# A change to a kernel

A Trainium2 kernel in raw Bass. Each change is traced through the code before it is run; then its result is given, and at the end why.

## The inputs

From the reference program:

~~~python
D_MODEL = 1024
BATCH = 1
SEQ = 512
DEPTH = 1
DEC_BATCH = 8
DEC_SEQ = 8
PAST_LEN = 1024
PAGE_SIZE = 128
GLA_HEADS = 4
GLA_DK = 64
GLA_DV = 128
GLA_GATE_RANK = 16
GLA_TAU = 16.0
GLA_CHUNK = 64
NSA_HEADS = 8
NSA_KV_HEADS = 2
NSA_GROUP = NSA_HEADS // NSA_KV_HEADS
NSA_HD = 64
CMP_LEN = 32
CMP_STRIDE = 16
SEL_BLOCK = 64
N_SEL = 8
WINDOW = 512
NSA_QBLOCK = 128
N_EXPERTS = 32
TOP_K = 4
D_EXPERT = 1024
SWIGLU_LIMIT = 7.0
SWIGLU_ALPHA = 1.702
MOE_BLOCK = 128
RMS_EPS = 1e-6
NEG_INF = -1e30
FORCE_SCORE = 1e4
GLA_QK_WIDTH = GLA_HEADS * GLA_DK
GLA_WIDTH = GLA_HEADS * GLA_DV
NSA_WIDTH = NSA_HEADS * NSA_HD
NSA_KV_WIDTH = 2 * NSA_KV_HEADS * NSA_HD
IN_SPLITS = (GLA_QK_WIDTH, GLA_QK_WIDTH, GLA_WIDTH, GLA_WIDTH, GLA_GATE_RANK,
             NSA_WIDTH, NSA_KV_WIDTH, NSA_KV_WIDTH, NSA_KV_WIDTH, 3 * NSA_HEADS)
D_IN = sum(IN_SPLITS)
MIX_WIDTH = GLA_WIDTH + NSA_WIDTH
kernel_name = "hymba_gla_nsa_moe_adaln_step"
~~~

The reference program's inputs, by name, type and shape:

~~~text
x_prompt: float32 [1, 512, 1024]
x_sample: float32 [8, 8, 1024]
c_prompt: float32 [1, 1024]
c_sample: float32 [8, 1024]
cache_cmp: float32 [1, 80, 128, 2, 2, 64]
cache_sel: float32 [1, 80, 128, 2, 2, 64]
state_win: float32 [1, 8, 512, 2, 2, 64]
state_gla: float32 [1, 8, 4, 64, 128]
page_table: int32 [8, 8]
w_ada: float32 [1, 1024, 6144]
b_ada: float32 [1, 6144]
g_mix: float32 [1, 1024]
g_ffn: float32 [1, 1024]
w_in: float32 [1, 1024, 2856]
w_a2: float32 [1, 16, 256]
b_a: float32 [1, 256]
g_gla: float32 [1, 128]
phi_pe: float32 [1, 2, 32, 64]
phi_w: float32 [1, 2, 2048, 64]
w_out: float32 [1, 1024, 1024]
w_router: float32 [1, 1024, 32]
b_router: float32 [1, 32]
w_gate: float32 [1, 32, 1024, 1024]
b_gate: float32 [1, 32, 1024]
w_up: float32 [1, 32, 1024, 1024]
b_up: float32 [1, 32, 1024]
w_down: float32 [1, 32, 1024, 1024]
b_down: float32 [1, 32, 1024]
g_final: float32 [1024]
~~~

## The kernel

This version passes the check below. Parts that the changes do not touch are left out, as marked.

~~~python
from contextlib import ExitStack
import numpy as np
import concourse.bass as bass
from concourse import mybir
F32 = mybir.dt.float32
F32R = mybir.dt.float32r
BF16 = mybir.dt.bfloat16
I32 = mybir.dt.int32
U32 = mybir.dt.uint32
ALU = mybir.AluOpType
ACT = mybir.ActivationFunctionType
AX = mybir.AxisListType
P = 128
# ... lines 14 to 16 left out
NSEQ, TS = 8, 8
# ... lines 18 to 20 left out
ST = NT - 1
PAST, PAGE = 1024, 128
GH, DK, DV, GRANK, CHUNK = 4, 64, 128, 16, 64
KVH, GRP, HD = 2, 4, 64
# ... lines 25 to 37 left out
DIN = C_NG + 3 * KVH * GRP
# ... lines 39 to 44 left out
def constants():
    p = np.arange(P)[:, None]
    cols, parts, at = {}, [], 0
    def put(name, a):
        nonlocal at
        full = np.zeros((P, a.shape[1]), np.float32)
        full[:a.shape[0]] = a
        cols[name] = (at, a.shape[1])
        parts.append(full)
        at += a.shape[1]
    c = np.arange(P)[None, :]
    put("ident", (p == c).astype(np.float32))
# ... lines 57 to 64 left out
    n_a = at
# ... lines 66 to 70 left out
    put("new_keys", np.concatenate([np.where((tok // TS == 2 * i + b2) & (tok % TS <= t8), 0, NEG)
                                    for i in range(NSEQ // 2)], 1))
    put("win_old", np.where(np.arange(TS)[None, :] > t8, 0, NEG))
    blk = np.arange(NCMP_P)[None, :]
    put("cmp_p", np.concatenate([np.where(blk * GAPS + 2 * GAPS - 1 <= t * P + p, 0, NEG)
                                 for t in range(SEQ // P) for _ in range(KVH)], 1))
    put("seq_of", (p // TS == np.arange(NSEQ)[None, :]).astype(np.float32))
    n_b = at - n_a
    pos = np.arange(NTOK)[None, :]
    put("scan", np.broadcast_to(np.where(pos < SEQ, pos % CHUNK != 0, pos % TS != 0), (P, NTOK)).astype(np.float32))
    return cols, np.ascontiguousarray(np.concatenate(parts, 1), np.float32), n_a, n_b
CONST_COLS, CONST_ARRAY, N_CONST_A, N_CONST_B = constants()
class Core:
    def __init__(self, nc, ctx, io):
        self.nc, self.ctx, self.io = nc, ctx, io
        self.arena_at = (nc.sbuf_base + 31) // 32 * 32
        self.arena = ctx.enter_context(nc.sbuf_tensor("arena", [P, ARENA], F32))
        self.psum = ctx.enter_context(nc.psum_tensor("banks", [P, 8, 512], F32))
        self.top = 0
        self.sems, self.carried = [], []
    def sem(self, name, carry=False):
        s = self.nc.alloc_semaphore(name=name)
        (self.carried if carry else self.sems).append(s)
        return s
    def stage_done(self):
        self.nc.clear_and_free_semaphores(self.sems)
        self.sems, self.carried = self.carried, []
        self.nc.all_engine_barrier()
    def named(self, name, at, words):
        return self.nc.alloc_sbuf_tensor_at(name, [P, words], F32, offset=self.arena_at + 4 * at)
    def take(self, words):
        at = self.top
        self.top += (words + 7) // 8 * 8
        return self.arena[:, at:at + words]
    def const(self, name):
        at, n = CONST_COLS[name]
        return self.consts[:, at:at + n]
class Stack:
    def __init__(self, core, at, end, tensor=None):
        self.tensor, self.at, self.end = core.arena if tensor is None else tensor, at, end
    def take(self, words):
        at = self.at
        self.at += (words + 7) // 8 * 8
        assert self.at <= self.end, (self.at, self.end)
        return self.tensor[:, at:at + words]
def linker(engine, sem):
    count = [0]
    def link(ins):
        count[0] += 1
        ins.then_inc(sem, 1)
        engine.wait_ge(sem, count[0])
    return link
# ... lines 123 to 128 stand in the diff
    ident = core.const("ident")
    own = Stack(core, core.z0, ARENA)
    CH = KT * CW
    landing, low, high = (core.named(name, own.at + at * CH, n * CH)
                          for name, at, n in (("w_in_landing", 0, 3), ("w_in_low", 0, 3), ("w_in_high", 3, 2)))
    own.take(3 * CH)
    early = [core.arena[:, own.at + i * 4 * D:own.at + (i + 1) * 4 * D].rearrange("p (k n) -> p k n", k=2) for i in range(4)]
    own.take(2 * CH)
    hTh, hTl = (core.named(name, own.at + i * KT * NTOK, KT * NTOK).rearrange("p (k n) -> p k n", k=KT)
                for i, name in enumerate(("hT_high", "hT_low")))
    own.take(2 * KT * NTOK)
    tmp = own.take(2 * D).rearrange("p (a n) -> p a n", a=2)
    scT = own.take(KT * 9).rearrange("p (k n) -> p k n", k=KT)
    shiftT, scaleT = (core.named(name, own.at + i * KT * 9, KT * 9).rearrange("p (k n) -> p k n", k=KT)
                      for i, name in enumerate(("shift_columns", "scale_columns")))
    own.take(2 * KT * 9)
    gT, stat = own.take(KT), own.take(2 * NT)
    pr = core.proj_flat
    c9, cexp, junk = pr[0:9, 0:D], pr[0:9, D:2 * D], pr[:, 2 * D:3 * D]
    hT = core.named("hT_full", core.pf + 3 * D, KT * NTOK).rearrange("p (k n) -> p k n", k=KT)
    late = [core.arena[:, i * 2 * D:(i + 1) * 2 * D] for i in range(2)]
    wflat = [landing[:, i * CH:(i + 1) * CH] for i in range(3)]
    wchunk = [w.rearrange("p (k n) -> p k n", k=KT) for w in wflat]
    wlow_flat = [low[:, i * CH:(i + 1) * CH] for i in range(3)]
    whigh_flat = [high[:, i * CH:(i + 1) * CH] for i in range(2)]
    wlow, whigh = ([w.rearrange("p (k n) -> p k n", k=KT) for w in flat] for flat in (wlow_flat, whigh_flat))
    w_ada = io["w_ada"].rearrange("a (p k) n -> (a p) k n", k=KT)
    w_in = io["w_in"].rearrange("a (p k) n -> (a p) k n", k=KT)
    STEPS = NCH * NT
    LATE = 2 * KT
    place_of = {NT + 3 * q // 2: q for q in range(LATE)}
    step_of = {q: i for i, q in place_of.items()}
    C_PS, ADA, XT = 0, 1, 4
    s_const, s_c, s_x, s_b, s_g = (core.sem(n) for n in ("const_in", "c_in", "x_in", "b_ada_in", "g_mix_in"))
    s_early = [core.sem(f"ada_early_in{i}") for i in range(4)]
    s_late = [core.sem(f"ada_late_in{i}") for i in range(2)]
    s_win = [core.sem(f"win_in{i}") for i in range(3)]
    s_lateused = core.sem("ada_late_used")
    s_cexp, s_silu, s_cT, s_scT = (core.sem(n) for n in ("c_exp", "c_silu", "cT_ps", "scT_ready"))
    s_mod, s_modcp, s_modT, s_scaled = (core.sem(n) for n in ("mod_ps", "mod_ready", "modT_ps", "modT_ready"))
    s_one, s_rstd, s_xn, s_xT, s_xTa, s_xTd = (core.sem(n) for n in ("sumsq_filled", "rstd_ready", "x_normed", "normedT_ps", "normedT_by_act", "normedT_by_dve"))
    s_full, s_hh, s_hl = (core.sem(n) for n in ("modulated", "modulated_rounded", "modulated_split"))
    s_pj, s_pja, s_pjd = (core.sem(n) for n in ("proj_ps", "proj_by_act", "proj_by_dve"))
    s_wh, s_wl = core.sem("w_in_rounded"), core.sem("w_in_split")
    s_wh0, s_wl0 = core.sem("first_w_in_rounded"), core.sem("first_w_in_split")
    s_dve, s_act = core.sem("dve_p1"), core.sem("act_p1")
    core.s_const = s_const
    core.mod_d = nc.dram_tensor("modulation", [9, 6 * D], F32).ap()
    core.s_modout = core.sem("mod_out", carry=True)
    with nc.Block() as block:
        @block.sync
        def _(sp):
# ... lines 181 to 193 left out
            sp.dma_start(core.consts, io["consts"][:, 0:N_CONST_A + N_CONST_B]).then_inc(s_const, 16)
# ... lines 195 to 220 left out
        def _(act):
# ... lines 222 to 229 left out
            link(act.activation(stat[:, NT:2 * NT], stat[:, 0:NT], ACT.Ln, scale=1.0 / D, bias=core.const("eps")))
# ... lines 231 to 256 left out
        def _(dve):
# ... lines 258 to 266 left out
            def columns(t):
# ... lines 268 to 270 left out
            for t, (t0, n) in enumerate(TILES):
# ... lines 272 to 275 left out
                if t >= 1:
                    columns(t - 1)
            columns(NT - 1)
# ... lines 279 to 338 left out
        def _(pe):
# ... lines 340 to 342 left out
            for kt in range(KT):
                last = pe.transpose(ps[:, C_PS, kt * 9:kt * 9 + 9], cv[:, kt, :], ident[0:9, 0:9])
            last.then_inc(s_cT, 1)
            for t, (t0, n) in enumerate(TILES):
# ... lines 347 to 351 left out
                for kt in range(KT):
                    last = pe.transpose(ps[:, XT + 2 * (t % 2) + kt // 4, (kt % 4) * n:(kt % 4) * n + n], xv[:, kt, :],
                                        ident[0:n, 0:n])
# ... lines 355 to 368 left out
            for n in range(4):
# ... lines 370 to 372 left out
                for kt in range(KT):
                    last = pe.matmul(ps[64 * (n % 2):64 * (n % 2) + 64, XT + n, kt * 9:kt * 9 + 9], mv[:, kt, :],
                                     ident[rows, 32 * n:32 * n + 9], start=True, stop=True)
# ... lines 376 to 407 left out
def gla(core):
    nc, io, ps = core.nc, core.io, core.psum
    proj, feat, mix = core.proj, core.feat, core.mix
    ident = core.const("ident")
    own = Stack(core, core.z0, core.z1 - 2 * DV - NSEQ * 2 * DV)
    CH = SEQ // CHUNK
# ... lines 414 to 428 left out
    maskp = core.const("gla_p").bitcast(I32)
    masks = core.const("gla_s").bitcast(I32)
# ... lines 431 to 441 left out
    core.s_kvout = core.sem("kv_stored", carry=True)
    core.n_kvout = 0
    def queries(bank, t0, n, h, e):
        q = ps[64 * e:64 * e + 64, bank, :].rearrange("p (i n) -> p i n", i=4)
        return feat[64 * h:64 * h + 64, QN + e:QN + GRP:2, t0:t0 + n], q[:, 2 * h:2 * h + 2, 0:n]
    KEYS = [(4, 0, 0), (4, 1, 0), (6, 0, 1), (6, 1, 1), (5, 0, 2)]
    def keys_at(t):
        bank, i, _ = KEYS[t]
        return ps[:, bank, 256 * i:256 * i + 256].rearrange("p (j n) -> p j n", j=2)
    def att_at(t, e):
        bank, i = (e + 2 * (t // 2), t % 2) if t < ST else (4 + e, 0)
        n = TILES[t][1]
        return ps[0:n, bank, 256 * i:256 * i + 2 * n].rearrange("p (j n) -> p j n", j=2)
    def kt_at(t):
        bank, i = (6 + t // 2, t % 2) if t < ST else (4, 0)
        return ps[0:TILES[t][1], bank, 256 * i:256 * i + 256]
    def update_at(c):
        bank = (6 if c < CH // 2 else 0) + c % 2
        i = c % (CH // 2) // 2
        return ps[:, bank, 256 * i:256 * i + 256].rearrange("p (j v) -> p j v", j=2)
    def update_b_at(b):
        bank = (6 if b < NSEQ // 2 else 0) + b % (NSEQ // 2) // 2
        return ps[:, bank, 256 * (b % 2):256 * (b % 2) + 256].rearrange("p (j v) -> p j v", j=2)
    def out_at(t, e):
        bank, i = (2 + 2 * (t // 2) + e, t % 2) if t < ST else (4 + e, 0)
        return ps[0:TILES[t][1], bank, 256 * i:256 * i + 256].rearrange("p (j v) -> p j v", j=2)
    half = [slice(0, 64), slice(64, 128)]
    with nc.Block() as block:
        @block.sync
        def _(sp):
# ... lines 472 to 475 left out
            sp.dma_start(scan, io["consts"][:, N_CONST_A + N_CONST_B:]).then_inc(s_in, 16)
# ... lines 477 to 521 left out
        def _(pe):
            for t, (t0, n) in enumerate(TILES):
                at = ps[0:GRANK, 6, t0:t0 + n] if t < ST else ps[0:GRANK, 7, 0:n]
                pe.transpose(at, proj[0:n, t, C_GA:C_GA + GRANK], ident[0:n, 0:n]).then_inc(s_ga, 1)
            def features(t):
# ... lines 527 to 530 left out
                for i in range(4):
                    last = pe.transpose(ps[:, 2 * (t % 2), i * P:i * P + n], pj[:, C_NQ + i * P:C_NQ + (i + 1) * P],
                                        ident[0:n, 0:n])
# ... lines 534 to 536 left out
                for i, c in enumerate((C_KS, C_KW, C_GQ, C_GQ + P)):
                    last = pe.transpose(ps[:, 2 * (t % 2) + 1, i * P:i * P + n], pj[:, c:c + P], ident[0:n, 0:n])
# ... lines 539 to 541 left out
                for j in range(2):
                    last = pe.transpose(keys_at(t)[:, j, 0:n], pj[:, C_GK + j * P:C_GK + (j + 1) * P], ident[0:n, 0:n])
# ... lines 544 to 557 left out
            for t in (ST, 0, 1, 2, 3):
                t0, n = TILES[t]
                for j in range(2):
                    last = pe.transpose(kt_at(t)[:, j * P:(j + 1) * P], kend[:, j, t0:t0 + n], ident)
# ... lines 562 to 640 left out
        def _(act):
# ... lines 642 to 654 left out
            act.activation(e1, e1, ACT.Ln, bias=core.const("one")).then_inc(s_l, 1)
# ... lines 656 to 673 left out
            for b in range(NSEQ):
                last = act.activation(kb[0:64, b, :], kt[0:64, ST, :], ACT.Copy, scale=core.const("seq_of")[0:64, b:b + 1])
# ... lines 676 to 687 left out
        def _(dve):
# ... lines 689 to 694 left out
            def move_keys(t0, n, count):
                bank = KEYS[t0][0]
                dve.wait_ge(s_fc, count)
                if n == 2:
                    dst = feat[:, GKF:GKF + 2, t0 * P:(t0 + 2) * P].rearrange("p j (t n) -> p t j n", t=2)
                    dve.tensor_copy(dst, ps[:, bank, :].rearrange("p (t j n) -> p t j n", t=2, j=2)).then_inc(s_fcd, 1)
# ... lines 701 to 800 left out
            for i in range(2):
                bank = (6, 0)[i]
                dve.wait_ge(s_ub, i + 1)
                s = ss[:, 4 * i:4 * i + 4]
                u = ps[:, bank:bank + 2, :].rearrange("p a (b j v) -> p (a b) j v", b=2, j=2)
# ... lines 806 to 809 left out
NTILE = NSEQ * PAST // (2 * PAGE)
# ... lines 811 to 813 left out
    core.phi = own.take(2 * GAPS * P).rearrange("p (c l n) -> p c l n", c=2, l=GAPS)
    early = own.take(SLOTS // 2 * 512).rearrange("p (u n) -> p u n", u=SLOTS // 2)
    core.pages = [early[:, i, :] for i in range(SLOTS // 2)]
    core.pe_in = own.take(P)
    core.page_no = own.take(64).bitcast(I32)
    core.r4 = own.take(2 * GH * NT).rearrange("p (a t h) -> p a t h", a=2, t=NT)
    core.s_phi, core.s_pageno = (core.sem(n, carry=True) for n in ("phi_in", "page_numbers_in"))
    core.s_page = [[core.sem(f"page_in{i}_{u}", carry=True) for u in range(2)] for i in range(SLOTS)]
# ... lines 822 to 828 left out
def compress(core):
    nc, io, ps = core.nc, core.io, core.psum
    proj, ident = core.proj, core.const("ident")
    own = Stack(core, core.z0, core.z1)
    NB = NCMP_S
    core.kc = own.take((NSEQ + 1) * NB).rearrange("p (s n) -> p s n", n=NB)
    core.vc = own.take((NSEQ + 1) * P).rearrange("p (s n) -> p s n", n=P)
    kc, vc = core.kc, core.vc
    core.z_att = own.at
    phi, pe_in = core.phi, core.pe_in
    late = own.take(SLOTS // 2 * 512).rearrange("p (u n) -> p u n", u=SLOTS // 2)
    core.pages = pages = core.pages + [late[:, i, :] for i in range(SLOTS // 2)]
    HALF = NSEQ // 2
# ... lines 842 to 852 left out
    LAST = number[("v", HALF)]
# ... lines 854 to 857 left out
    def evacuate(eng, n, copy):
# ... lines 859 to 865 left out
        if kind == "tile":
# ... lines 867 to 869 left out
            at = (i % (NTILE // 2)) * n0
            return copy(kvT[:, :, at:at + n0, :], src.rearrange("p (c n l) -> p c n l", c=2, l=GAPS))
# ... lines 872 to 878 left out
    with nc.Block() as block:
        @block.sync
        def _(sp):
            for i0 in range(SLOTS // 2, NTILE, 4):
                for i, page in page_numbers(core, sp, 0, range(i0, i0 + 4)):
                    if i >= SLOTS:
                        sp.wait_ge(s_tr, number[("tile", i - SLOTS)] + 1)
                    load_page(core, sp, 0, i, page)
            sp.wait_ge(core.s_kvout, core.n_kvout)
            sp.wait_ge(core.s_state_out, 32)
        @block.gpsimd
        def _(pool):
            for i0 in range(SLOTS // 2, NTILE, 4):
                for i, page in page_numbers(core, pool, 1, range(i0, i0 + 4)):
                    if i >= SLOTS:
                        pool.wait_ge(s_tr, number[("tile", i - SLOTS)] + 1)
                    load_page(core, pool, 1, i, page)
        @block.tensor
        def _(pe):
            def turn(n):
                kind, i = ROUNDS[n]
                if n >= 4:
                    evacuated(pe, n - 4)
                out = ps[:, n % 4, :]
                if kind == "prompt":
                    for t in range(ST):
                        last = pe.transpose(out[:, t * P:(t + 1) * P], proj[:, t, C_KC + i * P:C_KC + (i + 1) * P], ident)
                elif kind == "pe":
                    pe.wait_ge(core.s_phi, 160)
                    last = pe.transpose(out[:, 0:2 * CL], pe_in[0:2 * CL, :], ident[0:2 * CL, 0:2 * CL])
                elif kind == "tile":
                    for u in range(2):
                        pe.wait_ge(core.s_page[i % SLOTS][u], 16 * (i // SLOTS + 1))
                        for c in range(2):
                            last = pe.transpose(out[:, c * 256 + u * P:c * 256 + (u + 1) * P],
                                                pages[i % SLOTS][:, 256 * u + c * P:256 * u + (c + 1) * P], ident)
                else:
                    pe.wait_ge(s_vt, {0: 1, NSEQ: 2, HALF: 3}[i])
                    seqs, nb = (1, NCMP_P) if i == NSEQ else (HALF, NCMP_S)
                    for s in range(seqs):
                        last = pe.transpose(out[0:nb, s * P:(s + 1) * P], vT[:, i + s, 0:nb], ident)
                last.then_inc(s_tr, 1)
            def accumulate(half, upto):
                pe.wait_ge(s_tra, (upto + 1) // 2)
                pe.wait_ge(s_trd, upto // 2)
                for c in range(2):
                    for l in range(GAPS):
                        for h in range(KVH):
                            if half == 1 and l == 0:
                                pe.wait_ge(s_whole, 2 * c + h + 1)
                            rows = slice(64 * h, 64 * h + 64)
                            last = pe.matmul(ps[:, 4 + 2 * c + h, 0:subs(half)], phi[rows, c, l, :],
                                             kvT[rows, c, 0:subs(half), l],
                                             start=(l == 0), stop=(l == GAPS - 1))
# ... lines 933 to 944 stand in the diff
                return act.activation(o, s, ACT.Copy)
            def move_half(half):
                n = subs(half)
                for g in range(4):
                    c, h = divmod(g, 2)
                    act.wait_ge(s_acc, 4 * half + g + 1)
                    if half == 1:
                        act.wait_ge(s_whole, 4)
                    to, of = slice(64 * h, 64 * h + 64), slice(64 * (1 - h), 64 * (1 - h) + 64)
                    act.activation(part[to, c, 0:n], ps[of, 4 + g, 0:n], ACT.Copy).then_inc(s_part, 1)
            def finish(half):
                for c, dst in enumerate((kc, vT)):
                    act.wait_ge(s_whole, 4 * half + 2 * c + 2)
                    if half == 0 and c == 0:
                        act.wait_ge(s_whole, 4)
                    pe_bias = whole[:, 0, c, SUB_PE:SUB_PE + 1]
                    out = dst[:, HALF * half:HALF * (half + 1), 0:NCMP_S]
                    blocks = whole[:, half, c, 0:HALF * SUBS].rearrange("p (s n) -> p s n", n=SUBS)[:, :, 0:NCMP_S]
                    act.activation(out, blocks, ACT.Identity, bias=pe_bias).then_inc(s_vt if c else s_kc, 1)
                    if half == 0:
                        act.activation(dst[:, NSEQ, 0:NCMP_P], whole[:, 0, c, SUB_P:SUB_P + NCMP_P], ACT.Identity,
                                       bias=pe_bias).then_inc(s_vt if c else s_kc, 1)
            for n in range(0, FIRST, 2):
                evacuate(act, n, copy).then_inc(s_tra, 1)
                if n == 6:
                    rs = r4[:, 1].rearrange("p t h -> p (t h)")
                    act.wait_ge(s_ssq, 1)
                    act.activation(rs, r4[:, 0].rearrange("p t h -> p (t h)"), ACT.Ln, scale=1.0 / DV, bias=core.const("eps")
                                   ).then_inc(s_ln, 1)
                    act.wait_ge(s_ln, 1)
                    act.activation(rs, rs, ACT.Exp, scale=-0.5).then_inc(s_rs, 1)
            move_half(0)
            finish(0)
            for n in range(FIRST + FIRST % 2, LAST, 2):
                evacuate(act, n, copy).then_inc(s_tra, 1)
            move_half(1)
            finish(1)
            if LAST % 2 == 0:
                evacuate(act, LAST, copy).then_inc(s_tra, 1)
        @block.vector
        def _(dve):
            def add_halves(half):
                n = subs(half)
                for g in range(4):
                    c, h = divmod(g, 2)
                    dve.wait_ge(s_part, 4 * half + g + 1)
                    rows = slice(64 * h, 64 * h + 64)
                    dve.tensor_tensor(whole[rows, half, c, 0:n - 1], ps[rows, 4 + g, h:n - 1 + h],
                                      part[rows, c, 1 - h:n - h], ALU.add).then_inc(s_whole, 1)
            def finish_mix(t):
                n = TILES[t][1]
                o = mix[0:n, t, 0:512]
# ... lines 997 to 1013 left out
            for n in range(FIRST + 1 - FIRST % 2, LAST, 2):
                evacuate(dve, n, dve.tensor_copy).then_inc(s_trd, 1)
            add_halves(1)
            if LAST % 2 == 1:
                evacuate(dve, LAST, dve.tensor_copy).then_inc(s_trd, 1)
# ... lines 1019 to 1021 left out
    core.z_past = core.z1 - 4 * PAST // PAGE * 256 - 64
    top = Stack(core, core.z_past, core.z1)
    core.table = top.take(64).bitcast(I32)
    core.sel = top.take(4 * PAST // PAGE * 256).rearrange("p (u k n) -> p u k n", u=4, k=PAST // PAGE)
    core.win = core.proj[:, 0:ST, 0:SEQ // P * 256].rearrange("p u (k n) -> p u k n", k=SEQ // P)
    core.s_table = core.sem("table2_in", carry=True)
    more = core.feat.rearrange("p i n -> p (i n)")[:, GQF * NTOK:GQF * NTOK + 2 * SEQ // P * 256]
    core.more_win = more.rearrange("p (u k n) -> p u k n", u=2, k=SEQ // P)
    core.s_sel = [core.sem(f"sel_in{i}", carry=True) for i in range(HELD)]
    core.s_win = [core.sem(f"old_win_in{i}", carry=True) for i in range(HELD)]
# ... lines 1032 to 1049 left out
def prompt_attention(core):
    nc, io, ps = core.nc, core.io, core.psum
    proj, feat, mix, ident, kc, vc = core.proj, core.feat, core.mix, core.const("ident"), core.kc, core.vc
    past_buffers(core)
    own = Stack(core, core.z_att, core.z_past)
    core.gates = own.take(NT * 24).rearrange("p (t n) -> p t n", t=NT)
    core.identb = own.take(P // 2).bitcast(BF16)
    core.maskb = own.take((P + 256 + 8 + 8 * NCMP_P) // 2).bitcast(BF16)
    core.z_samp = own.at
# ... lines 1059 to 1070 left out
    NU = (SEQ // P) * GRP
    SC = HD ** -0.5
    NR = 5
    BACK, TURN, OUT, CMP = 4, 5, 7, 3 * P
# ... lines 1075 to 1079 left out
    s_o, s_oc, s_back, s_ou = (core.sem(n) for n in ("poT_ps", "poT_copied", "po_ps", "po_used"))
    s_dve = core.sem("dve_p4")
    def keys_of(u):
        return (u // GRP + 1) * P
# ... lines 1084 to 1096 left out
    with nc.Block() as block:
# ... lines 1098 to 1113 left out
        def _(act):
# ... lines 1115 to 1118 left out
            def exp_cmp(u):
                act.wait_ge(s_mc, u + 1)
                for h in range(KVH):
                    last = act.activation(pc[:, u % 2, h, :], ps[:, BACK, CMP + h * NCMP_P:CMP + (h + 1) * NCMP_P], ACT.Exp,
# ... lines 1123 to 1132 left out
            def copy_out(u):
                act.wait_ge(s_o, u + 1)
                copy(oT, ps[:, OUT, 0:3 * P].rearrange("p (b n) -> p b n", b=3)).then_inc(s_oc, 1)
# ... lines 1136 to 1149 left out
        def _(dve):
# ... lines 1151 to 1155 left out
            dve.tensor_copy(identb, ident)
            at = 0
            for name in ("causal", "new_keys", "win_old", "cmp_p"):
                m = core.const(name)
                dve.tensor_copy(maskb[:, at:at + m.shape[1]], m)
                at += m.shape[1]
            for h in range(2):
                here, there = slice(64 * h, 64 * h + 64), slice(64 * (1 - h), 64 * (1 - h) + 64)
                dve.tensor_copy(identx[here], ident[there])
                last = dve.tensor_copy(causalx[here], core.const("causal")[there])
# ... lines 1166 to 1168 left out
            def max_cmp(u):
# ... lines 1170 to 1173 left out
                link(dve.tensor_reduce(m, ps[:, BACK, CMP:CMP + KVH * NCMP_P].rearrange("p (h n) -> p h n", h=KVH), AX.X, ALU.max))
# ... lines 1175 to 1182 left out
            def factors(u):
                t, g = divmod(u, GRP)
# ... lines 1185 to 1189 left out
                gv = gates[:, t, :].rearrange("p (h g b) -> p b h g", h=KVH, g=GRP)[:, :, :, g]
                cv = c.rearrange("p (b h) -> p b h", h=KVH)
                link(dve.tensor_tensor(cv, cv, gv, ALU.mult))
            def finish(u):
                t, g = divmod(u, GRP)
# ... lines 1195 to 1198 left out
                dst = mix[:, t, 512:1024].rearrange("p (h g d) -> p g h d", h=KVH, g=GRP)[:, g]
# ... lines 1200 to 1220 left out
        def _(pe):
            cmp_at = P + 256 + 8
            def query(u, rows=slice(0, P)):
                t, g = divmod(u, GRP)
                return feat[rows, QN + g, t * P:(t + 1) * P]
            def score_cmp(u):
                t = u // GRP
# ... lines 1228 to 1231 left out
                out = ps[:, BACK, CMP:CMP + KVH * NCMP_P]
                pe.matmul(out, query(u), kzc, start=True, stop=False)
                pe.matmul(out, identb, maskb[:, cmp_at + t * 2 * NCMP_P:cmp_at + (t + 1) * 2 * NCMP_P],
                          start=False, stop=True).then_inc(s_scc, 1)
            def scores(u, b):
                nk = keys_of(u)
                if u >= 1:
                    pe.wait_ge(s_p[b], u)
                half = [slice(0, 64), slice(64, 128)]
                for h in range(KVH):
                    pe.matmul(ps[:, 2 * b + h, 0:nk], query(u, half[h]), feat[half[h], (KSF, KWF)[b], 0:nk],
                              start=True, stop=False)
                for i in range(2):
                    for h in range(KVH):
                        eye, mask = (identb, maskb[:, 0:P]) if i == h else (identx, causalx)
                        last = pe.matmul(ps[:, 2 * b + h, nk - P:nk], eye[half[h], :], mask[half[h], :],
                                         start=False, stop=(i == 1))
                last.then_inc(s_sc[b], 1)
            def to_key_major(u, r):
                k = NR * u + r
                if k >= 2:
                    moved(pe, k - 2)
                if r == 0:
                    pe.wait_ge(s_pc, u + 1)
                    for h in range(KVH):
                        last = pe.transpose(ps[0:NCMP_P, TURN + k % 2, h * P:(h + 1) * P], pc[:, u % 2, h, :], ident)
                else:
                    b, h = divmod(r - 1, KVH)
                    pe.wait_ge(s_p[b], u + 1)
                    for kb in range(u // GRP + 1):
                        last = pe.transpose(ps[:, TURN + k % 2, kb * P:(kb + 1) * P],
                                            pp[:, u % 2, b, h, kb * P:(kb + 1) * P], ident)
                last.then_inc(s_pt, 1)
            def values(u):
                if u >= 1:
                    pe.wait_ge(s_oc, u)
                nb = u // GRP + 1
                moved(pe, NR * u)
                for h in range(KVH):
                    pe.matmul(ps[64 * h:64 * h + 64, OUT, 0:P], vc[0:NCMP_P, NSEQ, h * HD:(h + 1) * HD], pTc[0:NCMP_P, h, :],
                              start=True, stop=True)
                for b in range(2):
                    moved(pe, NR * u + 2 * b + 1)
                    moved(pe, NR * u + 2 * b + 2)
                    c0 = (C_KS, C_KW)[b] + P
                    for kb in range(nb):
                        for h in range(KVH):
                            last = pe.matmul(ps[64 * h:64 * h + 64, OUT, (1 + b) * P:(2 + b) * P],
                                             proj[:, kb, c0 + h * HD:c0 + (h + 1) * HD], pT[:, b, h, kb * P:(kb + 1) * P],
                                             start=(kb == 0), stop=(kb == nb - 1))
                last.then_inc(s_o, 1)
            def back(u):
                pe.wait_ge(s_oc, u + 1)
                pe.wait_ge(s_pc, min(u + 3, NU))
                if u >= 1:
                    pe.wait_ge(s_ou, u)
# ... lines 1288 to 1293 stand in the diff
            scores(0, 1)
            for u in range(NU):
# ... lines 1296 to 1301 stand in the diff
                if u + 1 < NU:
                    scores(u + 1, 1)
                if u >= 1:
                    back(u - 1)
                values(u)
            back(NU - 1)
def sample_attention(core):
    nc, io, ps = core.nc, core.io, core.psum
    proj, feat, mix, ident, kc, vc = core.proj, core.feat, core.mix, core.const("ident"), core.kc, core.vc
    gates, identb, maskb = core.gates, core.identb, core.maskb
    own = Stack(core, core.z_samp, core.z1 - 4 * PAST // PAGE * 256 - 64)
    low = Stack(core, 0, core.z_consts)
    s_vin, s_win = core.s_sel, core.s_win
    NP, R = PAST // PAGE, NSEQ * TS
    NWT = SEQ // P
    NKS, NKW = PAST + R, SEQ + R
    NU, SC = NSEQ // 2, HD ** -0.5
    qs = own.take(NSEQ * 64).rearrange("p (b n) -> p b n", b=NSEQ)
    grow = own.take(NU * 3).rearrange("p (i b) -> p i b", b=3)
    kTs = [stack.take(2 * PAST).rearrange("p (s n) -> p s n", s=2) for stack in (own, low)]
    kTw = [stack.take(2 * SEQ).rearrange("p (s n) -> p s n", s=2) for stack in (own, low)]
    ss = [low.take(NKS) for _ in range(2)]
    ws = [low.take(NKW) for _ in range(2)]
    fresh = own.take(NU * 2 * R).rearrange("p (i b n) -> p i b n", i=NU, b=2)
    pc = own.take(NU * 64).rearrange("p (i n) -> p i n", i=NU)
    pT = own.take(16 * P).rearrange("p (k n) -> p k n", k=16)
    im, sc, sc2, bm = (own.take(NU * 16).rearrange("p (i n) -> p i n", i=NU) for _ in range(4))
    v8 = own.take(NU * 8).rearrange("p (i n) -> p i n", i=NU)
    mxc, suc, coc = (own.take(NU) for _ in range(3))
    mx, su, co = (own.take(NU * 2).rearrange("p (i b) -> p i b", b=2) for _ in range(3))
    res = feat[:, GAF, 0:2 * P].rearrange("p (u n) -> p u n", u=2)
    core.nsa_d = nsa_d = nc.dram_tensor("nsa_rows", [KVH, GRP, NSEQ, TS, HD], F32).ap()
    gate_d = nc.dram_tensor("gate_rows", [R, 24], F32).ap()
    A, W, O, F, T0 = 0, 2, 3, 4, 5
    CMP, IMP = 0, 3 * P
    rounds = [("k", 0, r) for r in range(6)] + [("k", 1, r) for r in range(6)]
    for i in range(NU):
        rounds += [("p", i, r) for r in range(4)]
        if i + 2 < NU:
            rounds += [("k", i + 2, r) for r in range(6)]
    LATE = HELD // 2
    number = {x: n for n, x in enumerate(rounds)}
    s_zero, s_q, s_gd, s_gr = (core.sem(n) for n in ("qs_zeroed", "qs_ready", "gates_out", "gate_rows_in"))
    s_tr, s_ea, s_ed = core.sem("tr_ps"), core.sem("tr_by_act"), core.sem("tr_by_dve")
    s_cs, s_mc, s_ec, s_fs, s_fc = (core.sem(n) for n in ("cmp_scores", "cmp_max", "cmp_exp", "fresh_scores", "fresh_copied"))
    s_im, s_imp = core.sem("imp_rows"), core.sem("imp_ps")
    s_sc, s_wc, s_taken = core.sem("scores_ps"), core.sem("win_copied"), core.sem("scores_masked")
    s_ms, s_mw, s_es, s_ew = (core.sem(n) for n in ("sel_max", "win_max", "sel_exp", "win_exp"))
    s_pv, s_res = (core.sem(n) for n in ("pv_ps", "res_ready"))
    core.s_rout = s_rout = [core.sem(f"res_out{u}", carry=True) for u in range(2)]
    s_dve = core.sem("dve_p5")
    def evacuate(eng, n, copy):
        kind, i, r = rounds[n]
# ... lines 1355 to 1366 left out
    with nc.Block() as block:
# ... lines 1368 to 1396 left out
        def _(act):
# ... lines 1398 to 1404 left out
            def window(i):
# ... lines 1406 to 1408 left out
                copy(ws[i % 2][:, 0:SEQ], ps[:, W, :]).then_inc(s_wc, 1)
# ... lines 1410 to 1416 left out
            copy(fresh, ps[:, F, :].rearrange("p (i b n) -> p i b n", i=NU, b=2)).then_inc(s_fc, 1)
            act.wait_ge(s_mc, 1)
            act.wait_ge(s_zero, 2)
            for i in range(NU):
                last = act.activation(pc[:, i, 0:NCMP_S], ps[:, O, CMP + i * NCMP_S:CMP + (i + 1) * NCMP_S], ACT.Exp, scale=SC,
# ... lines 1422 to 1436 left out
        def _(dve):
# ... lines 1438 to 1462 left out
            for h in range(KVH):
                rows = slice(64 * h, 64 * h + 64)
                for g in range(GRP):
# ... lines 1466 to 1469 left out
            link(dve.tensor_reduce(mxc, ps[:, O, CMP:CMP + NU * NCMP_S].rearrange("p (i n) -> p i n", i=NU), AX.X, ALU.max))
# ... lines 1471 to 1516 left out
        @block.tensor
        def _(pe):
            def take_bank(n):
                if n >= 3:
                    m = n - 3
                    pe.wait_ge(s_ea if by_act(m) else s_ed, sum(by_act(x) == by_act(m) for x in range(m + 1)))
            def evacuated(n):
                pe.wait_ge(s_ea, sum(by_act(x) for x in range(n + 1)))
                pe.wait_ge(s_ed, sum(not by_act(x) for x in range(n + 1)))
            def rows(i, s, bank, a, b, rhs, start, stop):
                return pe.matmul(ps[64 * s:64 * s + 64, bank, a:b], qs[:, 2 * i + s, :], rhs, start=start, stop=stop)
            def keys(i):
                for r in range(6):
                    n = number[("k", i, r)]
                    s, q = divmod(r, 3)
                    b = 2 * i + s
                    if q == 0:
                        pe.wait_ge(s_vin[b % HELD], 16 * NP * (b // HELD + 1))
                    if q == 2:
                        pe.wait_ge(s_win[b % HELD], 16 * (b // HELD + 1))
                    take_bank(n)
                    for k in range(4):
                        src = past_page(core, b, 4 * q + k)[:, 0:P] if q < 2 else past_window(core, b)[:, k, 0:P]
                        last = pe.transpose(ps[:, T0 + n % 3, k * P:(k + 1) * P], src, ident)
                    last.then_inc(s_tr, 1)
            def scores(i):
                evacuated(number[("k", i, 5)])
                if i > 0:
                    pe.wait_ge(s_taken, i)
                    pe.wait_ge(s_wc, i)
                for s in range(2):
                    rows(i, s, W, 0, SEQ, kTw[i % 2][:, s, :], True, False)
                pe.matmul(ps[:, W, 0:TS], identb, maskb[:, P + 256:P + 256 + TS], start=False, stop=True)
                for half in range(2):
                    for s in range(2):
                        last = rows(i, s, A + half, 0, 512, kTs[i % 2][:, s, half * 512:(half + 1) * 512], True, True)
                last.then_inc(s_sc, 1)
            def turn_weights(i):
                for r in range(4):
                    n = number[("p", i, r)]
                    if r == 0:
                        pe.wait_ge(s_es, i + 1)
                        pe.wait_ge(s_ew, i + 1)
                    take_bank(n)
                    if r == 0 and i > 0:
                        pe.wait_ge(s_pv, i)
                    s, w = ss[i % 2], ws[i % 2]
                    srcs = {0: [s[:, k * P:(k + 1) * P] for k in range(4)],
                            1: [s[:, k * P:(k + 1) * P] for k in range(4, 8)],
                            2: [s[:, PAST:NKS], w[:, SEQ:NKW], pc[:, i, :]],
                            3: [w[:, k * P:(k + 1) * P] for k in range(4)]}[r]
                    for k, src in enumerate(srcs):
# ... lines 1569 to 1574 stand in the diff
                def group(br, terms):
                    for k, (w, v) in enumerate(terms):
                        for s in range(2):
                            c = slice(64 * s, 64 * s + 64)
                            last = pe.matmul(ps[c, O, br * P:(br + 1) * P], w[:, c], v[s], start=(k == 0),
                                             stop=(k == len(terms) - 1))
                    return last
                two = range(2)
                group(0, [(pT[0:NCMP_S, 10], [vc[0:NCMP_S, 2 * i + s, :] for s in two])])
                group(1, [(pT[:, k], [past_page(core, 2 * i + s, k)[:, P:256] for s in two]) for k in range(NP)]
# ... lines 1585 to 1590 stand in the diff
                    last = rows(i, s, O, CMP + i * NCMP_S, CMP + (i + 1) * NCMP_S, kc[:, 2 * i + s, :], True, True)
            last.then_inc(s_cs, 1)
            for i in range(NU):
                for b, slot in enumerate((KSF, KWF)):
                    a = (2 * i + b) * R
                    for s in range(2):
                        rows(i, s, F, a, a + R, feat[:, slot, SEQ:NTOK], True, False)
                    last = pe.matmul(ps[:, F, a:a + R], identb, maskb[:, P + 64 * i:P + 64 * i + R], start=False, stop=True)
            last.then_inc(s_fs, 1)
            keys(0)
            scores(0)
            keys(1)
# ... lines 1603 to 1613 stand in the diff
                    keys(i + 2)
def routing_tables(core):
    words = 3 * 512
    own = Stack(core, 0, words, core.named("routing", core.z_consts - words, words))
    core.xg = own.take(D)
    core.row_of, core.weight_of = own.take(NSLOT).bitcast(I32), own.take(NSLOT)
    core.tokens, core.none = own.take(1).bitcast(I32), own.take(1).bitcast(I32)
    core.blocks = own.take(NSLOT + 5).bitcast(I32)
    core.eye, core.unit = own.take(P), own.take(1)
    core.s_xg = core.sem("rows_gathered", carry=True)
def write_table(core, dve, link, k0, k1, bank):
    src = core.psum[:, bank, 0:2 * (k1 - k0)].rearrange("p (w k) -> p w k", w=2)
    dve.tensor_scalar(core.tabf[:, k0:k1], src[:, 0, :], float(AWAY), None, ALU.add)
    link(dve.tensor_copy(core.weight_of[:, k0:k1], src[:, 1, :]))
    return dve.tensor_copy(core.row_of[:, k0:k1], core.tabf[:, k0:k1])
def gather_rows(core, pool):
    pool.indirect_dma_start(core.xg, None, core.h2_d, bass.IndirectOffsetOnAxis(ap=core.tokens.bitcast(U32), axis=0),
                            bounds_check=NTOK - 1, oob_is_err=False).then_inc(core.s_xg, 16)
def output_and_router(core):
    nc, io, ps = core.nc, core.io, core.psum
    x, mix, ident = core.x, core.mix, core.const("ident")
    routing_tables(core)
    own = Stack(core, core.pf, core.z1)
    core.gate2 = own.take(2 * D).rearrange("p (w n) -> p w n", w=2)
    core.z_moe = own.at
    mixT = own.take(KT * NTOK).rearrange("p (k n) -> p k n", k=KT)
    wout = own.take(KT * D).rearrange("p (k n) -> p k n", k=KT)
    gate2 = core.gate2
    core.w, core.mats, core.s_w = expert_weights(core)
    late = Stack(core, core.z_late, ARENA - N_SPLIT)
    core.at_row = at_row = late.take(NT * TOPK * P).rearrange("p (t j r) -> p t j r", t=NT, j=TOPK)
    core.at_over = at_over = late.take(NT * TOPK * 2 * OVER).rearrange("p (t j w k) -> p t j w k", t=NT, j=TOPK, w=2)
    core.tabf = late.take(NSLOT)
    own.end = core.z_late
    wt, wn = (own.take(NT * TOPK).rearrange("p (t j) -> p t j", t=NT) for _ in range(2))
    wr = own.take(KT * NE).rearrange("p (k n) -> p k n", k=KT)
    gffn, br, junk = own.take(D), own.take(NE), own.take(D)
    h2 = own.take(2 * D).rearrange("p (u n) -> p u n", u=2)
    own = Stack(core, late.at, core.z1)
    ex = own.take(6 * D).rearrange("p (w v n) -> p w v n", w=2, v=3)
    h2T = own.take(KT * P).rearrange("p (k n) -> p k n", k=KT)
    stat = own.take(2 * NT)
    lg = own.take(NT * NE).rearrange("p (t e) -> p t e", t=NT)
    v8 = own.take(NT * 8).rearrange("p (t e) -> p t e", t=NT)
    i8 = own.take(NT * 8).bitcast(U32).rearrange("p (t e) -> p t e", t=NT)
    i8f = own.take(NT * TOPK).rearrange("p (t e) -> p t e", t=NT)
    nv0, wsum = own.take(NT), own.take(NT)
    oh = own.take(NT * TOPK * NE).rearrange("p (t j e) -> p t j e", t=NT, j=TOPK)
    selb = own.take(NT * NE // 2).bitcast(BF16).rearrange("p (t e) -> p t e", t=NT)
    beforeb, onesb = own.take(P // 2).bitcast(BF16), own.take(P // 2).bitcast(BF16)
    cnt, nover, oend, ostart, ones = (own.take(NE) for _ in range(5))
    pick = own.take(TOPK * NE).rearrange("p (j e) -> p j e", j=TOPK)
# ... lines 1666 to 1677 left out
    core.h2_d = nc.dram_tensor("h2_rows", [NTOK, D], F32).ap()
    core.ffn_d = nc.dram_tensor("ffn_rows", [NTOK, D], F32).ap()
    core.bias_d = nc.dram_tensor("bias_parts", [NE, 3, 3 * D], BF16).ap()
# ... lines 1681 to 1691 left out
    with nc.Block() as block:
# ... lines 1693 to 1758 left out
        def _(pe):
            def to_feature_major(src, n, bank):
                v = src.rearrange("s (p k) -> s k p", k=KT)
                for kt in range(KT):
                    last = pe.transpose(ps[:, bank + kt // 4, (kt % 4) * n:(kt % 4) * n + n], v[:, kt, :], ident[0:n, 0:n])
# ... lines 1764 to 1840 left out
        def _(act):
# ... lines 1842 to 1846 left out
            def preload():
                link(act.activation(dummy, core.const("one"), ACT.Ln))
# ... lines 1849 to 1859 left out
            for t, (t0, n) in enumerate(TILES):
# ... lines 1861 to 1864 left out
                link(act.activation(stat[0:n, NT + t:NT + t + 1], stat[0:n, t:t + 1], ACT.Ln,
                                    scale=1.0 / D, bias=core.const("eps")[0:n, :]))
# ... lines 1867 to 1875 left out
        def _(dve):
            link = linker(dve, s_dve)
            link(dve.memset(ones, 1.0))
            dve.tensor_copy(beforeb, core.const("before"))
            dve.tensor_copy(onesb, bcast(core.const("one")[:, 0], 1, P)).then_inc(s_wb, 1)
            dve.tensor_copy(ek[:, 0:NE], core.const("iota_e"))
            dve.tensor_copy(core.eye, ident)
            dve.tensor_copy(core.unit, core.const("one"))
# ... lines 1884 to 1896 left out
            def choose(t):
# ... lines 1898 to 1905 left out
                link(dve.tensor_tensor(oh[0:n, t], bcast(core.const("iota_e")[0:n, :], 1, TOPK), bcast(i8f[0:n, t, :], 2, NE),
# ... lines 1907 to 1922 left out
            def place(t):
# ... lines 1924 to 1929 left out
                dve.tensor_scalar(tok4[0:n], low4[0:n], core.const("token")[0:n, t:t + 1], None, ALU.mult)
# ... lines 1931 to 1934 left out
                dve.tensor_tensor(at_row[0:n, t], bcast(core.const("iota_p")[0:n, :], 1, TOPK), bcast(r, 2, P), ALU.is_equal
# ... lines 1936 to 1976 left out
            link(dve.tensor_tensor(cmpk[one], bcast(oend[one, :], 1, OVER), bcast(core.const("iota_k")[one, 0:OVER], 2, NE),
# ... lines 1978 to 1988 left out
            link(dve.tensor_tensor(at_over[:, :, :, 0, :], bcast(bcast(core.const("iota_k")[:, 0:OVER], 1, TOPK), 1, NT),
# ... lines 1990 to 1992 left out
            dve.tensor_tensor(at_over[:, :, :, 0, :], at_over[:, :, :, 0, :],
                              bcast(bcast(core.const("token"), 2, TOPK), 3, OVER), ALU.mult)
# ... lines 1995 to 2002 left out
    core.moe = Stack(core, 0, words, core.named("expert_buffers", core.z_moe, words))
    w = core.moe.take(LANDING * QK * D).rearrange("p (s k n) -> p s k n", s=LANDING, k=QK)
    core.moe.end = LANDING * QK * D + 5 * D
    core.z_late = core.z_moe + core.moe.end
# ... lines 2007 to 2013 left out
def experts(core):
    nc, ps = core.nc, core.psum
# ... lines 2016 to 2022 left out
    ident, one = core.eye, core.unit
# ... lines 2024 to 2054 left out
    with nc.Block() as block:
# ... lines 2056 to 2138 left out
        def _(pe):
            nb, nb1, nb2, _ = used_blocks(pe)
            def start_with_bias(m, n, bank):
                pe.wait_ge(s_bias[m], 32 * n)
                for c in range(2):
                    r0 = bias_row(m, c)
                    pe.matmul(ps[:, bank + c, :], ones[r0:r0 + 3, :], bias[r0:r0 + 3, m // 2, :], start=True, stop=False)
            def product(m, xs, bank, before):
                for q in range(4):
                    j = 4 * m + q
                    pe.wait_ge(s_rest, before + q + 1)
                    for i in range(QK):
# ... lines 2151 to 2155 left out
                        for x, wt, c in terms:
                            last = pe.matmul(ps[:, bank + c, :], x[:, kt * P:(kt + 1) * P].bitcast(F32R), wt.bitcast(F32R),
                                             start=False, stop=(kt == KT - 1 and x is xs[1]))
                    last.then_inc(s_used, 1)
            def turn(src, sem):
                v = src.rearrange("s (p k) -> s k p", k=KT)
                for kt in range(KT):
                    last = pe.transpose(ps[:, TB + kt // 4, (kt % 4) * P:(kt % 4 + 1) * P], v[:, kt, :], ident)
# ... lines 2164 to 2277 left out
        def _(dve):
# ... lines 2279 to 2313 left out
            def step(k, prev, last=False):
                at = first_of(prev)
                for j in range(4, 7):
                    rest_part(j, prev)
                read_gate(k, at + 4)
# ... lines 2319 to 2325 left out
                activations(k, at + 8)
# ... lines 2327 to 2337 left out
    core.f = Stack(core, core.z_late, ARENA - N_SPLIT).take(NT * D).rearrange("p (t d) -> p t d", t=NT)
    core.s_f = [core.sem(f"sums_in{t}", carry=True) for t in range(NT)]
def combine(core):
# ... lines 2341 to 2351 left out
    with nc.Block() as block:
# ... lines 2353 to 2361 left out
        def _(act):
            link = linker(act, s_act)
            act.wait_ge(s_one, 1)
            for a, b in GROUPS:
# ... lines 2366 to 2371 left out
                link(act.activation(r, stat[:, a:b], ACT.Ln, scale=1.0 / D, bias=core.const("eps")))
# ... lines 2373 to 2398 left out
def build(nc, io, stages=None):
    with ExitStack() as ctx:
        core = Core(nc, ctx, io)
        core.x = core.take(NT * D).rearrange("p (t d) -> p t d", t=NT)
        core.mod = core.take(3 * 512).rearrange("p (b n) -> p b n", b=3)
        core.z_consts = core.top
        core.consts = core.take(N_CONST_A + N_CONST_B)
        core.pf = core.top
        core.proj_flat = core.take(NT * DIN)
        core.proj = core.proj_flat.rearrange("p (t n) -> p t n", t=NT)
        core.z0, core.z1 = core.top, core.top + ZONE
        mixed = Stack(core, core.z1, ARENA)
        core.mix = mixed.take(NT * D).rearrange("p (t d) -> p t d", t=NT)
        core.feat = mixed.take(NF * NTOK).rearrange("p (i n) -> p i n", i=NF)
# ... lines 2413 to 2415 left out
def kernel(**inputs):
# ... lines 2417 to 2420 left out
    for name in INPUTS:
        a = np.ascontiguousarray(inputs[name])
        arrays["in_" + name] = a
        io[name] = nc.dram_tensor("in_" + name, a.shape, mybir.dt.from_np(a.dtype), kind="ExternalInput").ap()
    arrays["consts"] = CONST_ARRAY
    io["consts"] = nc.dram_tensor("consts", CONST_ARRAY.shape, F32, kind="ExternalInput").ap()
    for i, shape in enumerate(OUTPUTS):
        io[f"out_{i}"] = nc.dram_tensor(f"out_{i}", shape, F32, kind="ExternalOutput").ap()
# ... lines 2429 to 2431 left out
~~~

## The check

Each version is built for the chip and then run in the instruction-level simulator with its race detector on. The run must end, and the outputs must be finite and agree with the reference within bounds. A version can fail by a data race, a semaphore race, a deadlock, NaN or inf, wrong values, a read of memory that it has not written, or a refusal by the build. The simulator fills memory that was never written with NaN and refuses most reads of bytes that still belong to an earlier tile. The race detector takes semaphore waits and drains, with what follows from them, as order. Queue order serves between TensorE's matmuls and transposes, except in the row-tile case below; on another engine it does not order a compute instruction's write after an earlier compute instruction's read, whatever the distance. It also counts as data races, when nothing orders them, two engines on one PSUM bank and 32-partition quadrant, reads included; two matmuls from different row tiles of one tiling mode into one bank and quadrant; and two Pool instructions in which different Q7 cores both read or both write the same 16 partitions, the cores being counted from each operand's start partition. A wait on an engine's compute instruction covers its earlier compute instructions. Most reads of SBUF or PSUM bytes last written under another tensor's name are refused, padding included.

## Change 1, to the kernel above

~~~diff
--- before.py
+++ after.py
@@ -123,6 +123,9 @@
 def bcast(ap, dim, n):
     shape = list(ap.shape)
     return ap.unsqueeze(dim).to_broadcast(shape[:dim] + [n] + shape[dim:])
+def keep_busy(core, pe, bank, n, at=0, columns=256):
+    for _ in range(n):
+        pe.matmul(core.psum[:, bank, at:at + columns], core.const("ident"), core.consts[:, 0:columns], start=True, stop=True)
 def project(core):
     nc, io, ps = core.nc, core.io, core.psum
     mod, proj, x, consts = core.mod, core.proj, core.x, core.consts
@@ -933,12 +936,15 @@
                             if l == GAPS - 1:
                                 last.then_inc(s_acc, 1)
             for n in range(FIRST):
+                if n == 2:
+                    keep_busy(core, pe, 7, 2)
                 turn(n)
             accumulate(0, FIRST)
             for n in range(FIRST, LAST):
                 turn(n)
             accumulate(1, LAST)
             turn(LAST)
+            keep_busy(core, pe, (LAST + 1) % 4, 2)
         @block.scalar
         def _(act):
             def copy(o, s):
@@ -1288,6 +1294,7 @@
                 for b in range(3):
                     last = pe.transpose(ps[:, BACK, b * P:(b + 1) * P], oT[:, b, :], ident)
                 last.then_inc(s_back, 1)
+            keep_busy(core, pe, OUT, 5)
             pe.wait_ge(s_prep, 1)
             score_cmp(0)
             scores(0, 0)
@@ -1296,6 +1303,8 @@
                 if u + 1 < NU:
                     scores(u + 1, 0)
                 for r in range(NR):
+                    if 0 < u < 2 * GRP and r >= 1:
+                        keep_busy(core, pe, OUT, 1, CMP, P)
                     to_key_major(u, r)
                     if r == 1 and u + 1 < NU:
                         score_cmp(u + 1)
@@ -1569,6 +1578,7 @@
                         last = pe.transpose(ps[0:src.shape[1], T0 + n % 3, k * P:(k + 1) * P], src, ident)
                     last.then_inc(s_tr, 1)
             def values(i):
+                keep_busy(core, pe, F, 4)
                 evacuated(number[("p", i, 3)])
                 if i > 0:
                     pe.wait_ge(s_res, i)
@@ -1585,6 +1595,7 @@
                       + [(pT[0:64, 8], [proj[0:64, ST, C_KS + P:C_KS + 256] for s in two])])
                 group(2, [(pT[:, 12 + k], [past_window(core, 2 * i + s)[:, k, P:256] for s in two]) for k in range(NWT)]
                       + [(pT[0:64, 9], [proj[0:64, ST, C_KW + P:C_KW + 256] for s in two])]).then_inc(s_pv, 1)
+            keep_busy(core, pe, W, 4)
             pe.wait_ge(s_q, 1)
             for i in range(NU):
                 for s in range(2):
@@ -1603,11 +1614,13 @@
             pe.wait_ge(s_im, 1)
             pe.matmul(ps[:, O, IMP:IMP + NU * 16], core.const("same_q"), im.rearrange("p i n -> p (i n)"), start=True, stop=True
                       ).then_inc(s_imp, 1)
+            keep_busy(core, pe, F, 9)
             for i in range(NU):
                 if i + 1 < NU:
                     scores(i + 1)
                 turn_weights(i)
                 if i + 2 < LATE:
+                    keep_busy(core, pe, F, 5)
                     keys(i + 2)
                 values(i)
                 if LATE <= i + 2 < NU:
~~~

### Trace

1. The hunks, in order.
- Helper `keep_busy(core, pe, bank, n, at, columns)`: n fp32 matmuls, stationary `ident`, moving `core.consts[:, 0:columns]`, into `ps[:, bank, at:at+columns]` on all four quadrants. No wait, no increment.
- compress: two into bank 7 before `turn(2)`; two into bank `(LAST + 1) % 4` after `turn(LAST)`.
- prompt_attention: five into OUT (bank 7), columns 0:256, before `pe.wait_ge(s_prep, 1)`; one into OUT, columns 384:512, before `to_key_major(u, r)` for 0 < u < 8 and r = 1..4.
- sample_attention: four into F (bank 4) at the head of `values(i)`; four into W (bank 2) before `pe.wait_ge(s_q, 1)`; nine into F after the importance matmul; five into F before an early `keys(i + 2)`.

2. Are the operands legal and written? `ident` is [128,128] and the moving side is [128,256] or [128,128], fp32 in SBUF. The output is 256 or 128 fp32 words, inside one 2 KiB bank. `put` fills every constant column with zeros before placing values, and `sp.dma_start(core.consts, ...)` loads the array in the first stage. Later scratch, `low = Stack(core, 0, core.z_consts)`, ends where the constants begin. The bytes belong to the arena name throughout. Closed.

3. compress, bank 7. The accumulators are `ps[:, 4 + 2 * c + h, ...]`; bank 7 is c = 1, h = 1. `turn(n)` uses `n % 4`, so turns 0 and 1 touch banks 0 and 1. `move_half(0)` reads bank 7 only after `s_acc >= 4`, which follows the fillers on TensorE. The real group then opens with `start=(l == 0)`, so filler sums are not added. The earlier stage lies behind `all_engine_barrier`. Closed.

4. compress, tail. Bank `(LAST + 1) % 4` equals `(LAST - 3) % 4`, last filled by turn LAST-3. `turn(LAST)` itself waits for evacuation LAST-4. Is LAST-3 still being copied? `accumulate(1, LAST)` waits `s_tra >= (LAST + 1) // 2` and `s_trd >= LAST // 2`. ScalarE takes even rounds and VectorE odd ones, so these counts cover every round 0..LAST-1. Closed by those two waits.

5. prompt_attention, the five starters. Bank 7 was compress's accumulator, behind the stage barrier. In this stage its reader is `copy_out(0)`, which waits `s_o >= 1` from `values(0)`. Every OUT group there opens with start. Closed.

6. prompt_attention, the per-round filler. The other user of OUT is ScalarE: `act.wait_ge(s_o, u + 1)`, then `copy(oT, ps[:, OUT, 0:3 * P]...).then_inc(s_oc, 1)`. Columns 384:512 are disjoint from 0:384. Does that protect the access? The Trainium skill's PSUM page says two engines on one bank and quadrant collide even at disjoint columns, and that the bank is the unit to guard. So the filler must follow `copy_out(u - 1)`.

7. First trip, u = 0: the filler is excluded. `values(0)` ends with `last.then_inc(s_o, 1)`, making s_o = 1 and releasing `copy_out(0)`. TensorE then goes straight into u = 1.
- `scores(2, 0)` waits `s_p[0] >= 1 + 1`, the branch-0 probabilities of unit 1.
- `to_key_major(1, 0)` has k = 5: `moved(pe, 3)`, then `s_pc >= 2`.
- The filler for r = 1 writes bank 7.
No `s_oc` wait lies between. `s_oc >= 1` comes only in `back(0)`, after all five rounds, and again in `values(1)`.

8. Could another wait stand in for `s_oc`? `moved(pe, 3)` concerns unit 0, and `values(0)` had already waited for rounds through `moved(4)` before it raised s_o. That evacuation therefore precedes `copy_out(0)` and cannot cover it. At r = 2 the newest such wait is `moved(4)`, no better. At r = 3 it is `moved(5)`, round 0 of unit 1, which might follow the copy.

9. The remaining candidates are `s_p[0] >= 2` and `s_pc >= 2`. Their work needs `scores(1, 0)` and `score_cmp(1)`, both issued in iteration 0 before `values(0)`. They can therefore complete without `copy_out(0)`. They would cover it only if ScalarE's program placed `copy_out(0)` before an instruction they depend on. The ScalarE main loop is in lines left out, so its order cannot be read. Nothing printed supplies the edge, and the printed pipeline points away from it: scores for unit u + 1 are issued ahead of `values(u)` so that their exponentials can overlap it, and `back(u - 1)` is delayed past the rounds to let the copy finish.

10. Middle trip, u = 4: `values(3)` makes s_o = 4; `scores(5, 0)` waits `s_p[0] >= 5`; `to_key_major(4, 0)` waits `moved(18)` and `s_pc >= 5`; the filler follows, while `s_oc >= 4` is first asked in `back(3)`. Last filler trip, u = 7: `moved(33)`, `s_pc >= 8`, then the filler, with `s_oc >= 7` later. The pattern is the same on seven units. The fillers destroy no value, since columns 384:512 of OUT have no reader and all groups of `values(u - 1)` are closed; the harm is the bank conflict.

11. sample_attention, W. The four fillers precede every use of bank 2. `scores(0)` writes W with start=True after them, and ScalarE reads W later than that. The previous stage is behind the barrier. Closed.

12. sample_attention, F. Bank 4 holds fresh scores, read by ScalarE in `copy(fresh, ps[:, F, :]...).then_inc(s_fc, 1)`. Do the nine fillers overtake it? ScalarE next exponentiates `pc` after that copy, and TensorE passes `pe.wait_ge(s_im, 1)` for the importance rows. Those are made from compressed-attention weights, so the wait would reach back past the copy; the VectorE lines making them are left out. Later F fillers follow the same wait and no printed line reads F again. No fault shown.

13. Weighing. Compress, W and F are ordered as far as printed. The exposed access is the OUT filler at r = 1 and 2, separated from ScalarE's read of bank 7 by no `s_oc` wait. Its safety depends wholly on an unseen ScalarE order that the printed pipelining makes unlikely. The forecast is a PSUM bank race between the filler and `copy_out(u - 1)`, first possible at u = 1.

Verdict before the run: it fails with a data race (chance of passing: 32 in 100).

### Result

The version failed with a data race.

~~~text
PsumBankConflict: PSUM bank conflict (core 0): Activation READ(banks) and the earlier PE WRITE(banks) both use PSUM bank 7, partitions 0-31, and nothing orders them: the earlier instruction is PE instruction #1481 and engine Activation is only synchronized with PE instructions through #1468.
Prior Instruction I-5083 :  PE Matmult out=[dt.float32@banks_set+3968:[[4096, 128], [1, 128]]] in=[dt.float32@arena_set+6656:[[53200, 128], [1, 128]], dt.float32@arena_set+6656:[[53200, 128], [1, 128]]] start_tensor_calc=True stop_tensor_calc=True tile_size=(128, 128) tile_position=(0, 0) 
Current Instruction I-4177 : ACT Activation wait:S[poT_ps]>=1 out=[dt.float32@arena_set+31328:[[53200, 128], [1, 384]]] in=[dt.float32@banks_set+3584:[[4096, 128], [1, 384]], 0, 1, 0] func=ActivationFunctionType.Copy  update:S[poT_copied]++1
~~~

## Trying a fix

Step 7 found it. Write offset 3968 = 7·512 + 384 makes PE #1481 the OUT filler; the Activation, waiting `poT_ps` >= 1 and covering PE through #1468, is `copy_out(0)`. The filler needs a bank whose reader has finished: the TURN bank just freed by `moved(pe, k - 2)`, without an early `s_oc` wait.

~~~diff
--- before.py
+++ after.py
@@ -1258,4 +1258,6 @@
                 if k >= 2:
                     moved(pe, k - 2)
+                if 0 < u < 2 * GRP and r >= 1:
+                    keep_busy(core, pe, TURN + k % 2, 1, CMP, P)
                 if r == 0:
                     pe.wait_ge(s_pc, u + 1)
@@ -1304,6 +1306,4 @@
                     scores(u + 1, 0)
                 for r in range(NR):
-                    if 0 < u < 2 * GRP and r >= 1:
-                        keep_busy(core, pe, OUT, 1, CMP, P)
                     to_key_major(u, r)
                     if r == 1 and u + 1 < NU:
~~~

The filler now writes the bank that the round's transposes already take, after the same `moved` wait and before `s_pt` rises. Columns 384:512 are either rewritten by the fourth transpose or left over, so no count or value changes. `moved` is not printed, but the original transposes at r = 2 and 4 lean on it alone. The remaining risk is a hidden fault at the sample fillers in F, whose VectorE chain is unprinted; it looks small. Chance of passing: 88 in 100.

The patched version passed the check.

The run confirms the cure: ScalarE's copy of OUT no longer meets an unordered filler in its bank; it was not run on a chip. The fillers stay, but issue after `moved` instead of ahead of that wait. "either rewritten by the fourth transpose" is false for the filler's own round: u < 8 gives at most two transposes, so columns 384:512 are left over. The forecast relied on the unprinted `moved`. The F fillers were not tested alone.

## Why change 1 failed

The deciding rule, in the check and on the skill's PSUM page, is that two engines conflict by bank and quadrant, disjoint columns included. Before the change, TensorE's writes to OUT in this loop came from `values(u)`, which first waits `s_oc` for u, so the previous copy had finished. By the skill page a chip can be harmed when the accesses overlap: PSUM_COLLISION and, mostly, wrong data read.

The trace in hindsight. The forecast was right. Steps 6 to 8 decided it, and their waits hold when recounted, as do the u = 4 and u = 7 figures of step 10. Step 9 guessed at ScalarE's left-out order; the message settles it, since nothing ordered the pair. For the fillers after r = 1, its list of candidates passes over the left-out lines of `score_cmp(u + 1)`, which is issued after that round. Step 12 leaned on left-out VectorE lines, and steps 3, 5 and 11 on a stage barrier whose call is left out. The patched version keeps the compress, W and F fillers and the five starters in OUT, and the check accepts them in the simulator.

To carry over. When a matmul is added to a PSUM bank and quadrant that another engine accesses, order the two: either a wait that covers that access stands before the matmul, or the access waits for the matmul, as `copy_out(0)` does for the five starters. Unused columns of the bank give no protection.
